# A change to a kernel

A Trainium2 kernel in raw Bass for eight cores. Each change is traced through the code before it is run; then its result is given, and at the end why.

## The inputs

From the reference program:

~~~python
D_MODEL = 1024
BATCH = 4
SEQ = 8192
DEPTH = 4
N_MIXERS = 2
EPS = 1e-6
CHUNK = 128
A_WIDTH = 2 * D_MODEL
A_GROUPS = 8
A_GROUP_DIM = A_WIDTH // A_GROUPS
B_WINDOWS = (2, 4, 8, 16)
B_GROUPS = len(B_WINDOWS)
B_WIDTH = D_MODEL
B_GROUP_DIM = B_WIDTH // B_GROUPS
D_FF = ((8 * D_MODEL + 3 * 256 - 1) // (3 * 256)) * 256
N_A_LAYERS = (DEPTH + 1) // 2
N_B_LAYERS = DEPTH // 2
kernel_name = 'hybrid_gmlp_pool_swiglu_trunk'
def setup_inputs(seed: int = 0) -> dict:
    key = jax.random.key(seed)
    ks = jax.random.split(key, 20)
    f32 = jnp.float32
    d = D_MODEL
    x = jax.random.normal(ks[0], (BATCH, SEQ, d), f32)
    a_w_in = jax.random.normal(ks[1], (N_A_LAYERS, d, 2 * A_WIDTH), f32) * d ** -0.5
    a_ln_g = 1.0 + 0.02 * jax.random.normal(ks[2], (N_A_LAYERS, A_WIDTH), f32)
    a_ln_b = 0.02 * jax.random.normal(ks[3], (N_A_LAYERS, A_WIDTH), f32)
    a_w_s = jnp.tril(jax.random.normal(ks[4], (N_A_LAYERS, A_GROUPS, CHUNK, CHUNK), f32) * CHUNK ** -0.5)
    a_b_s = 1.0 + 0.1 * jax.random.normal(ks[5], (N_A_LAYERS, A_GROUPS, CHUNK), f32)
    a_w_out = jax.random.normal(ks[6], (N_A_LAYERS, A_WIDTH, d), f32) * A_WIDTH ** -0.5
    b_w_in = jax.random.normal(ks[7], (N_B_LAYERS, d, B_WIDTH), f32) * d ** -0.5
    b_w_grp = jax.random.normal(ks[8], (N_B_LAYERS, B_GROUPS, B_GROUP_DIM, B_GROUP_DIM), f32) * B_GROUP_DIM ** -0.5
    b_scale = 1.0 + 0.1 * jax.random.normal(ks[9], (N_B_LAYERS, B_WIDTH), f32)
    b_w_out = jax.random.normal(ks[10], (N_B_LAYERS, B_WIDTH, d), f32) * B_WIDTH ** -0.5
    mix_pre_g = 1.0 + 0.02 * jax.random.normal(ks[11], (DEPTH, d), f32)
    mix_post_g = 1.0 + 0.02 * jax.random.normal(ks[12], (DEPTH, d), f32)
    ffn_pre_g = 1.0 + 0.02 * jax.random.normal(ks[13], (DEPTH, d), f32)
    ffn_post_g = 1.0 + 0.02 * jax.random.normal(ks[14], (DEPTH, d), f32)
    ffn_w_gate = jax.random.normal(ks[15], (DEPTH, d, D_FF), f32) * d ** -0.5
    ffn_w_up = jax.random.normal(ks[16], (DEPTH, d, D_FF), f32) * d ** -0.5
    ffn_w_down = jax.random.normal(ks[17], (DEPTH, D_FF, d), f32) * D_FF ** -0.5
    return {'x': x, 'a_w_in': a_w_in, 'a_ln_g': a_ln_g, 'a_ln_b': a_ln_b,
            'a_w_s': a_w_s, 'a_b_s': a_b_s, 'a_w_out': a_w_out,
            'b_w_in': b_w_in, 'b_w_grp': b_w_grp, 'b_scale': b_scale, 'b_w_out': b_w_out,
            'mix_pre_g': mix_pre_g, 'mix_post_g': mix_post_g,
            'ffn_pre_g': ffn_pre_g, 'ffn_post_g': ffn_post_g,
            'ffn_w_gate': ffn_w_gate, 'ffn_w_up': ffn_w_up, 'ffn_w_down': ffn_w_down}
~~~

## The kernel

This version passes the check below. Parts that the changes do not touch are left out, as marked.

~~~python
import numpy as np
import concourse.bass as bass
import concourse.mybir as mybir
from concourse.bass_utils import run_bass_kernel_spmd
F32 = mybir.dt.float32
BF16 = mybir.dt.bfloat16
I32 = mybir.dt.int32
AF = mybir.ActivationFunctionType
ALU = mybir.AluOpType
AX = mybir.AxisListType
NCORES = 8
D = 1024
KC = 8
T = 512
NCHUNK = 33
SKIP = 31
DFF = 2816
NJ = DFF // 128
NJP = NJ // 2
EPS = 1e-6
MAGIC = float(0x5F3759DF)
GC_LNG, GC_LNB, GC_BSC, GC_N = 0, 32, 64, 80
BASE = 16512
PIECE = 8192
W_BYTES = 135168
DN_OFF = NJP * PIECE
class Op:
    __slots__ = ("eng", "fn", "deps", "sig", "sigidx", "dsem", "dval", "pos", "gidx", "clk", "ckey")
    def __init__(self, eng, fn, dsem=None, dval=0):
        self.eng = eng
        self.fn = fn
# ... lines 32 to 34 left out
        self.dsem = dsem
        self.dval = dval
class Sched:
    ENGS = ("pe", "act", "dve", "pool", "sp")
    def __init__(self):
        self.ops = {e: [] for e in self.ENGS}
        self.res = {}
        self.dma_count = {}
        self.eclk = {e: {} for e in self.ENGS}
        self.gcount = 0
    def add(self, eng, fn, reads=(), writes=(), dsem=None, after=()):
        if dsem is not None:
            self.dma_count[dsem] = self.dma_count.get(dsem, 0) + 16
            op = Op(eng, fn, dsem, self.dma_count[dsem])
            op.ckey = ("dma", id(dsem))
            op.pos = op.dval
        else:
            op = Op(eng, fn)
            op.ckey = eng
            op.pos = len(self.ops[eng]) + 1
        self.gcount += 1
        op.gidx = self.gcount
        deps = {id(d): d for d in after}
        res = self.res
        for k in reads:
            rec = res.get(k)
            if rec is not None and rec[0] is not None:
                deps[id(rec[0])] = rec[0]
        for k in writes:
            rec = res.get(k)
            if rec is not None:
                if rec[0] is not None:
                    deps[id(rec[0])] = rec[0]
                for r in rec[1].values():
                    deps[id(r)] = r
        cand = []
        for d in deps.values():
            if d is op:
                continue
            if d.dsem is None and op.dsem is None and d.eng == eng and eng == "pe":
                continue
            cand.append(d)
        ek = self.eclk[eng]
        cand.sort(key=lambda d: -d.gidx)
        for d in cand:
            if ek.get(d.ckey, 0) >= d.pos:
                continue
            op.deps.append(d)
            for k, v in d.clk.items():
                if ek.get(k, 0) < v:
                    ek[k] = v
        clk = dict(ek)
        clk[op.ckey] = op.pos
        op.clk = clk
        rkey = op.ckey if op.dsem is None else (op.ckey, op.pos)
        for k in reads:
            rec = res.get(k)
            if rec is None:
                res[k] = [None, {rkey: op}]
            else:
                rec[1][rkey] = op
        for k in writes:
            res[k] = [op, {}]
        self.ops[eng].append(op)
        return op
    def emit(self, nc, engsem):
        for e in self.ENGS:
            for op in self.ops[e]:
                for d in op.deps:
                    if d.dsem is None:
                        d.sig = True
        for e in self.ENGS:
            n = 0
            for op in self.ops[e]:
                if op.dsem is None and op.sig:
                    n += 1
                    op.sigidx = n
        ops = self.ops
        def run(eng_name, eng):
            seen = {}
            for op in ops[eng_name]:
                need = {}
                for d in op.deps:
                    if d.dsem is not None:
                        sem, val = d.dsem, d.dval
                    else:
                        sem, val = engsem[d.eng], d.sigidx
                    k = id(sem)
                    if k not in need or need[k][1] < val:
                        need[k] = (sem, val)
                for k, (sem, val) in need.items():
                    if seen.get(k, 0) < val:
                        eng.wait_ge(sem, val)
                        seen[k] = val
                inst = op.fn(eng)
                if op.dsem is not None:
                    inst.then_inc(op.dsem, 16)
                elif op.sig:
                    inst.then_inc(engsem[eng_name], 1)
        with nc.Block() as block:
            @block.tensor
            def _(e):
                run("pe", e)
            @block.scalar
            def _(e):
                run("act", e)
            @block.vector
            def _(e):
                run("dve", e)
            @block.gpsimd
            def _(e):
                run("pool", e)
            @block.sync
            def _(e):
                run("sp", e)
                for sem, cnt in self.dma_count.items():
                    e.wait_ge(sem, cnt)
def split_chunks(n):
    sizes = {0: [4] * (n // 4), 1: [4] * (n // 4 - 2) + [3] * 3, 2: [4] * (n // 4 - 1) + [3] * 2,
# ... lines 154 to 160 left out
class Tile_:
    def __init__(self, pidx, kind, layer, i, chunks, last):
        self.pidx, self.kind, self.layer, self.i = pidx, kind, layer, i
        self.chunks, self.last = chunks, last
        self.n = len(chunks) * 128
def build_nc():
    nc = bass.Bass("TRN2", target_bir_lowering=False)
    S = Sched()
    def dram(name, shape, dt=F32, kind="ExternalInput"):
        return nc.dram_tensor(name, list(shape), dt, kind=kind).ap()
    x_in = dram("x_in", [NCHUNK, 128, D])
    y_out = dram("y_out", [NCHUNK, 128, D], kind="ExternalOutput")
    xs = nc.dram_tensor("xs", [NCHUNK, 128, D], F32).ap()
    hs = nc.dram_tensor("hs", [NCHUNK, 128, D], BF16).ap()
# ... lines 175 to 183 left out
    gvec_d = dram("gvec", [128, GC_N])
# ... lines 185 to 189 left out
    KG = 256
# ... lines 191 to 196 left out
        def v(self, c0=0, n=None):
            if n is None:
                n = self.cols - c0
            return self.t[:, c0:c0 + n]
        def k(self, c0=0, n=None):
            if n is None:
                n = self.cols - c0
            lo = self.off + c0 * self.esz
            hi = lo + n * self.esz
            return tuple(range(lo // KG, (hi + KG - 1) // KG))
    o = W_BYTES
    NXR, NHB, NST = 4, 2, 8
    XR = [Buf("XR%d" % i, o + i * 4096, 1024, F32) for i in range(NXR)]
    o += NXR * 4096
    HB = [Buf("HB%d" % i, o + i * 2048, 1024, BF16) for i in range(NHB)]
    o += NHB * 2048
    TMP = Buf("TMP", o, 1024, F32)
    MSA = [Buf("MSA%d" % i, o + i * 2048, 512, F32) for i in range(2)]
    o += 4096
    GPRE = Buf("GPRE", o, 1024, F32)
    o += 4096
    GPOST = Buf("GPOST", o, 1024, F32)
    o += 4096
    H = [Buf("H%d" % i, o + i * 8192, 4096, BF16) for i in range(2)]
    o += 16384
    GREG = o
    G = Buf("G", GREG, NJ * T, BF16)
    SG = Buf("SG", GREG + 24576, 512, F32)
    XP = [Buf("XP%d" % i, GREG + i * 4096, 1024, F32) for i in range(2)]
    U = Buf("U", GREG + 8192, 16 * T, BF16)
    BSB = Buf("BSB", GREG + 12288, 1024, F32)
    MSA.append(Buf("MSA2", GREG + 24576, 512, F32))
    PL = [Buf("PL%d" % i, GREG + i * 8192, 4096, BF16) for i in range(2)]
    NP = 5
    P = [Buf("P%d" % i, GREG + 16384 + i * 2048, 1024, BF16) for i in range(NP)]
    o += 26624
    ONE = Buf("ONE", o, 128, BF16)
    o += 256
    IDN = Buf("IDN", o, 128, BF16)
    o += 256
    GV = Buf("GV", o, GC_N, F32)
    o += 512
    LN = Buf("LN", o, 64, F32)
    o += 256
    ST = [Buf("ST%d" % i, o + i * 64, 16, F32) for i in range(NST)]
    o += NST * 64
    assert BASE + o <= 229344, o
    GU = [Buf("GU%d" % i, i * PIECE, 4096, BF16) for i in range(NJP)]
    DN = Buf("DN", DN_OFF, NJ * D, BF16)
    WV = [Buf("WV%d" % i, 16384 + i * PIECE, 4096, BF16) for i in range(4)]
    WU = [Buf("WU%d" % i, 49152 + i * PIECE, 4096, BF16) for i in range(4)]
    WO = Buf("WO", 81920, 16 * D, BF16)
    BIAS = Buf("BIAS", 0, 2048, F32)
    WSM = Buf("WSM", 8192, 1024, BF16)
    WSA = [Buf("WSA%d" % i, b, 1024, F32) for i, b in enumerate((114688 + 3 * 4096, 10240))]
    GP0 = Buf("GP0", 10240, 1024, F32)
    MASK = Buf("MASK", 14336, 128, F32)
    V = [Buf("V%d" % i, 114688 + i * 4096, 2048, BF16) for i in range(4)]
    JV = Buf("JV", 131072, 2048, BF16)
    WGF = Buf("WGF", 0, 2048, F32)
    WGT = Buf("WGT", 8192, 2048, BF16)
    WBO = Buf("WBO", 12288, KC * D, BF16)
    PM = Buf("PM", 49152, 3 * 512, BF16)
    WBI = Buf("WBI", 57344, KC * D, BF16)
    W2 = Buf("W2", 73728, KC * D, BF16)
    ps = nc.alloc_psum_tensor("ps", [128, 4096], F32)
    engsem = {e: nc.alloc_semaphore("sem_" + e) for e in ("pe", "act", "dve", "pool")}
    sems = {}
    def sem(name):
        if name not in sems:
            sems[name] = nc.alloc_semaphore("s_" + name)
        return sems[name]
    def dma(q, name, out, in_, reads, writes, after=()):
        S.add(q, lambda e: e.dma_start(out=out, in_=in_), reads, writes, dsem=sem(name), after=after)
    def mm(out, lhsT, rhs, start, stop, reads, writes):
        return S.add("pe", lambda e: e.matmul(out, lhsT=lhsT, rhs=rhs, start=start, stop=stop), reads, writes)
    def act(out, in_, func, reads, writes, scale=None, accum=None):
        kw = {}
        if scale is not None:
            kw["scale"] = scale
        if accum is not None:
            kw["accum_out"] = accum
        return S.add("act", lambda e: e.activation(out=out, in_=in_, func=func, **kw), reads, writes)
    def dve(fn, reads, writes):
        return S.add("dve", fn, reads, writes)
    def kb(b, n=1):
        return tuple(("ps", b + i) for i in range(n))
    def bank(b, n=512):
        return ps[:, b * 512:b * 512 + n]
    rot = {"b": 0, "st": 0, "hb": 0}
    def single():
        b = rot["b"]
        rot["b"] = (b + 1) % 8
        return b
    def pair():
        if rot["b"] % 2:
            rot["b"] = (rot["b"] + 1) % 8
        b = rot["b"]
        rot["b"] = (b + 2) % 8
        return b
    def stat():
        rot["st"] = (rot["st"] + 1) % NST
        return rot["st"]
    def hbuf():
        rot["hb"] = (rot["hb"] + 1) % NHB
        return rot["hb"]
    passes = [("A", 0), ("F", 0), ("B", 1), ("F", 1), ("A", 2), ("F", 2), ("B", 3), ("F", 3)]
    npass = len(passes)
    tiles = []
    for pidx, (kind, layer) in enumerate(passes):
        cs = split_chunks(NCHUNK)
        for i, c in enumerate(cs):
            tiles.append(Tile_(pidx, kind, layer, i, c, i == len(cs) - 1))
    for i, t in enumerate(tiles):
        t.idx = i
        t.h = H[i % 2]
    first = tiles[0]
    pre_list = [(t, c) for t in tiles for c in t.chunks if t.pidx == 0]
    post_list = [(t, c) for t in tiles for c in t.chunks]
    def gain_row(pidx, post):
        kind, layer = passes[pidx][0], passes[pidx][1]
        return (8 if kind == "F" else 0) + (4 if post else 0) + layer
    def load_gain(buf, name, r):
        dma("sp", name, buf.v(), gains[r].partition_broadcast(128), (), buf.k())
    cnt = {"xp": len(first.chunks), "xr": 0, "pre": 0, "post": 0}
    def xp_load():
        q = cnt["xp"]
        if q >= len(pre_list):
            return
        cnt["xp"] = q + 1
        b = XP[q % 2]
        dma("sp", "xp%d" % (q % 2), b.v(), x_in[pre_list[q][1]], (), b.k())
    def xr_load():
        q = cnt["xr"]
        if q >= len(post_list):
            return
        cnt["xr"] = q + 1
        t, c = post_list[q]
        b = XR[q % NXR]
        if t.pidx == 0:
            dma("sp", "xr%d" % (q % NXR), b.v(), x_in[c], (), b.k())
        else:
            dma("sp", "xr%d" % (q % NXR), b.v(), xs[c], (("xs", c),), b.k())
    def rstd(s, w):
        b, ks = ST[s], (("st", s),)
        x, y, c = b.v(2, w), b.v(4, w), b.v(6, w)
        dve(lambda e: e.tensor_scalar(out=x, in0=b.v(0, w), scalar1=EPS * 256.0, scalar2=None, op0=ALU.add), ks, ks)
        dve(lambda e: e.tensor_scalar(out=y.bitcast(I32), in0=x.bitcast(I32), scalar1=-0.5, scalar2=MAGIC,
                                      op0=ALU.mult, op1=ALU.add), ks, ks)
        for a in (3.0, 12.0):
            if w == 1:
                dve(lambda e: e.scalar_tensor_tensor(out=c, in0=y, scalar=y, in1=x, op0=ALU.mult, op1=ALU.mult),
                    ks, ks)
            else:
                dve(lambda e: e.tensor_tensor(out=c, in0=y, in1=y, op=ALU.mult), ks, ks)
                dve(lambda e: e.tensor_tensor(out=c, in0=c, in1=x, op=ALU.mult), ks, ks)
            dve(lambda e, a=a: e.scalar_tensor_tensor(out=y, in0=c, scalar=a, in1=y, op0=ALU.subtract,
                                                      op1=ALU.mult, reverse0=True), ks, ks)
    def square(src, keys, junk, s, col):
        act(junk.v(), src, AF.Square, keys, junk.k() + (("st", s),), scale=0.5, accum=ST[s].v(col, 1))
    def normed(xb, gain, hb, s, col):
        r = ST[s].v(4 + col, 1)
        dve(lambda e: e.scalar_tensor_tensor(out=hb.v(), in0=xb.v(), scalar=r, in1=gain.v(), op0=ALU.mult,
                                             op1=ALU.mult), xb.k() + gain.k() + (("st", s),), hb.k())
    def hcols(t, ci):
        o_ = t.h.v().rearrange("p (k t) -> p k t", k=KC)[:, :, ci * 128:(ci + 1) * 128]
        return o_, tuple(x for k in range(KC) for x in t.h.k(k * T + ci * 128, 128))
    def pre0():
        q = cnt["pre"]
        if q >= len(pre_list):
            return None
        cnt["pre"] = q + 1
        t, c = pre_list[q]
        ci = t.chunks.index(c)
        xb = XR[q] if t is first else XP[q % 2]
        hb = HB[hbuf()]
        s = stat()
        square(xb.v(), xb.k(), hb, s, 0)
        rstd(s, 1)
        normed(xb, GP0, hb, s, 0)
        o_, keys = hcols(t, ci)
        if t is first:
            b = single()
            pb = bank(b).bitcast(BF16)
            for k in range(KC):
                p_, i_ = pb[:, k * 128:(k + 1) * 128], hb.v(k * 128, 128)
                S.add("pe", lambda e, p_=p_, i_=i_: e.transpose(p_, i_, IDN.v()), hb.k(k * 128, 128) + IDN.k(), kb(b))
            return act(o_, pb.rearrange("p (k t) -> p k t", k=KC), AF.Copy, kb(b), keys)
        S.add("sp", lambda e: e.dma_start_transpose(out=o_, in_=hb.v()), hb.k(), keys,
              dsem=sem("tr%d_%d" % (t.idx % 2, ci)))
        xp_load()
    hq = []
    def hload(i):
        if i < len(tiles) and tiles[i].pidx > 0:
            for ci in range(len(tiles[i].chunks)):
                hq.append((tiles[i], ci))
    def hstep():
        if not hq:
            return
        t, ci = hq.pop(0)
        o_, keys = hcols(t, ci)
        in_ = hs[t.chunks[ci]]
        S.add("sp", lambda e: e.dma_start_transpose(out=o_, in_=in_), (("hs", t.chunks[ci]),), keys,
              dsem=sem("hl%d_%d" % (t.idx % 2, ci)))
    def hall(t):
        while hq and hq[0][0] is t:
            hstep()
    pending = []
    def finish(s, col, hb, i):
        q, t, c = pending.pop(0)
        xb = XR[q % NXR]
        if t.pidx < npass - 1:
            normed(xb, GPRE, hb, s, col)
            dma("sp", "hs%d" % i, hs[c], hb.v(), hb.k(), (("hs", c),))
        xr_load()
        if q + 1 < len(post_list) and post_list[q + 1][0].pidx != t.pidx and t.pidx + 2 < npass:
            load_gain(GPRE, "gpre", gain_row(t.pidx + 2, False))
    def flush():
        if not pending:
            return
        q, t, c = pending[0]
        s, i = stat(), hbuf()
        if t.pidx < npass - 1:
            square(XR[q % NXR].v(), XR[q % NXR].k(), HB[i], s, 0)
            rstd(s, 1)
        finish(s, 0, HB[i], i)
    def post(b):
        q = cnt["post"]
        cnt["post"] = q + 1
        t, c = post_list[q]
        xb, s, i = XR[q % NXR], stat(), hbuf()
        pv = bank(b, 1024)
        two = bool(pending) and pending[0][1].pidx < npass - 1
        square(pv, kb(b, 2), HB[i], s, 0)
        if two:
            o_ = XR[pending[0][0] % NXR]
            square(o_.v(), o_.k(), HB[i], s, 1)
        rstd(s, 2 if two else 1)
        r = ST[s].v(4, 1)
        dve(lambda e: e.scalar_tensor_tensor(out=TMP.v(), in0=pv, scalar=r, in1=GPOST.v(), op0=ALU.mult,
                                             op1=ALU.mult), kb(b, 2) + GPOST.k() + (("st", s),), TMP.k())
        dve(lambda e: e.tensor_tensor(out=xb.v(), in0=TMP.v(), in1=xb.v(), op=ALU.add), TMP.k() + xb.k(), xb.k())
        if t.pidx == npass - 1:
            dma("sp", "st%d" % (q % NXR), y_out[c], xb.v(), xb.k(), ())
        else:
            dma("sp", "st%d" % (q % NXR), xs[c], xb.v(), xb.k(), (("xs", c),))
        if pending:
            finish(s, 1, HB[i], i)
        if q + 1 < len(post_list) and post_list[q + 1][0].pidx != t.pidx:
            load_gain(GPOST, "gpost", gain_row(t.pidx + 1, True))
        pending.append((q, t, c))
        hstep()
    deferred = []
    todo = []
    def wload(name, buf, c0, n, ap, after=()):
        dma("pool", name, buf.v(c0, n), ap, (), buf.k(c0, n), after)
    def ld_gu(l, jp, after=()):
        wload("gu%d" % jp, GU[jp], 0, 4096, w_gu[l, jp], after)
    def ld_dn(l, q, after=()):
        n = min(4096, NJ * D - q * 4096)
        wload("dn%d" % q, DN, q * 4096, n, w_dn[l][:, q * 4096:q * 4096 + n], after)
    def ld_v(j, q, after=()):
        wload("av%d" % q, WV[q], 0, 4096, w_av[j, q], after)
    def ld_u(j, q, after=()):
        wload("au%d" % q, WU[q], 0, 4096, w_au[j, q], after)
    def ld_o(j, q, after=()):
        wload("ao%d" % q, WO, q * 4096, 4096, w_ao[j][:, q * 4096:(q + 1) * 4096], after)
    def ld_bi(j, q):
        wload("bi%d" % q, WBI, q * 4096, 4096, w_bi[j][:, q * 4096:(q + 1) * 4096])
    def ld_bo(j, q):
        wload("bo%d" % q, WBO, q * 4096, 4096, w_bo[j][:, q * 4096:(q + 1) * 4096])
    def ld_b(j, jp):
        if jp == 0:
            dma("sp", "wgf", WGF.v(), w_bg[j], (), WGF.k())
        elif jp in (4, 5):
            ld_bo(j, jp - 4)
        elif jp == 7:
            wload("pm", PM, 0, 1536, pm_d)
        elif jp in (8, 9):
            ld_bi(j, jp - 8)
    def ld_ws(j):
        dma("sp", "ws", WSA[j].v(), wsT_d[j], (), WSA[j].k())
        dma("sp", "mask", MASK.v(), maskT_d, (), MASK.k())
    def ld_bs(j):
        dma("sp", "bs", BSB.v(), bs_d[j].partition_broadcast(128), (), BSB.k())
    def next_pass(t):
        return passes[t.pidx + 1] if t.pidx + 1 < npass else None
    last = {"pe": None}
    def project(lhs, lkeys, nk, rhs, rkeys):
        b = pair()
        for k in range(nk):
            for hf in range(2):
                last["pe"] = mm(bank(b + hf), lhs(k), rhs(k, hf), k == 0, k == nk - 1, lkeys(k) + rkeys(k, hf), kb(b + hf))
        return b
    def run_deferred():
        if deferred:
            deferred.pop(0)()
    def run_todo(op):
        if todo:
            todo.pop(0)([op])
    def tile_f(t):
        l, n, h = t.layer, t.n, t.h
        np_ = next_pass(t) if t.last else None
        order = list(range(NJ))
        if t.i == 0 and passes[t.pidx - 1][0] == "B":
            order = [8, 9, 10, 11, 16, 17, 14, 15, 12, 13] + list(range(0, 8)) + list(range(18, NJ))
        elif t.i == 0:
            order = list(range(4, 8)) + list(range(0, 4)) + list(range(8, NJ))
        hall(t)
        for jn, j in enumerate(order):
            jp, jj = divmod(j, 2)
            b = pair()
            for hf in range(2):
                for k in range(KC):
                    c0 = hf * 2048 + k * 256 + jj * 128
                    pe = mm(bank(b + hf, n), GU[jp].v(c0, 128), h.v(k * T, n), k == 0, k == KC - 1,
                            GU[jp].k(c0, 128) + h.k(k * T, n), kb(b + hf))
            act(SG.v(0, n), bank(b, n), AF.Silu, kb(b), SG.k(0, n))
            o_, a_, s_ = G.v(j * T, n), bank(b + 1, n), SG.v(0, n)
            dve(lambda e, o_=o_, a_=a_, s_=s_: e.tensor_tensor(out=o_, in0=a_, in1=s_, op=ALU.mult),
                kb(b + 1) + SG.k(0, n), G.k(j * T, n))
            if np_ is not None and jj == 1:
                if np_[0] == "A":
                    if jp == 1:
                        ld_ws(np_[1] // 2)
                    elif 2 <= jp < 6:
                        ld_v(np_[1] // 2, jp - 2)
                else:
                    ld_b(np_[1] // 2, jp)
            if jn == 2 and not deferred:
                flush()
            if jn % 2 == 1:
                run_todo(pe)
                run_deferred()
        hload(t.idx + 2)
        for ci in range(len(t.chunks)):
            b = project(lambda k: G.v(k * T + ci * 128, 128), lambda k: G.k(k * T + ci * 128, 128), NJ,
                        lambda k, hf: DN.v(k * D + hf * 512, 512), lambda k, hf: DN.k(k * D + hf * 512, 512))
            if np_ is not None and np_[0] == "A" and ci < 3:
                ld_u(np_[1] // 2, ci, [last["pe"]])
            post(b)
        if np_ is not None and np_[0] == "A":
            ld_bs(np_[1] // 2)
    def setup_ws(j):
        dve(lambda e: e.tensor_tensor(
            out=WSM.v().rearrange("p (g t) -> p g t", g=8), in0=WSA[j].v().rearrange("p (g t) -> p g t", g=8),
            in1=MASK.v().unsqueeze(1).broadcast_to([128, 8, 128]), op=ALU.mult), WSA[j].k() + MASK.k(), WSM.k())
    def setup_bias(j):
        b = pair()
        for hf in range(2):
            mm(bank(b + hf), ONE.v(), WSM.v(hf * 512, 512), True, True, ONE.k() + WSM.k(hf * 512, 512), kb(b + hf))
        for fc in range(16):
            g = fc // 2
            dve(lambda e, fc=fc, g=g: e.scalar_tensor_tensor(
                out=BIAS.v(fc * 128, 128), in0=ps[:, b * 512 + g * 128:b * 512 + (g + 1) * 128],
                scalar=GV.v(GC_LNB + j * 16 + fc, 1), in1=BSB.v(g * 128, 128), op0=ALU.mult, op1=ALU.add),
                kb(b, 2) + GV.k() + BSB.k(g * 128, 128), BIAS.k(fc * 128, 128))
    def ln_v(lo, hi):
        n = hi - lo
        kr = tuple(("ln", i) for ci in range(lo, hi) for i in (4 * ci, 4 * ci + 1, 4 * ci + 2, 4 * ci + 3, 16 + ci))
        ks = tuple(("lnc", ci) for ci in range(lo, hi))
        def c(i):
            return LN.v(i + lo, n)
        def op(fn, reads=()):
            dve(fn, ks + reads, ks)
        op(lambda e: e.tensor_reduce(out=c(20), in_=LN.v(4 * lo, 4 * n).rearrange("p (c v) -> p c v", v=4),
                                     axis=AX.X, op=ALU.add), kr)
        op(lambda e: e.tensor_scalar(out=c(20), in0=c(20), scalar1=1.0 / 2048.0, scalar2=None, op0=ALU.mult))
        op(lambda e: e.scalar_tensor_tensor(out=c(24), in0=c(20), scalar=256.0, in1=c(20), op0=ALU.mult,
                                            op1=ALU.mult))
        op(lambda e: e.scalar_tensor_tensor(out=c(28), in0=c(16), scalar=256.0 / 2048.0, in1=c(24), op0=ALU.mult,
                                            op1=ALU.subtract), kr)
        op(lambda e: e.tensor_scalar(out=c(28), in0=c(28), scalar1=0.0, scalar2=EPS * 256.0, op0=ALU.max,
                                     op1=ALU.add))
        op(lambda e: e.tensor_scalar(out=c(32).bitcast(I32), in0=c(28).bitcast(I32), scalar1=-0.5, scalar2=MAGIC,
                                     op0=ALU.mult, op1=ALU.add))
        for a in (3.0, 12.0):
            op(lambda e: e.tensor_tensor(out=c(36), in0=c(32), in1=c(32), op=ALU.mult))
            op(lambda e: e.tensor_tensor(out=c(36), in0=c(36), in1=c(28), op=ALU.mult))
            op(lambda e, a=a: e.scalar_tensor_tensor(out=c(32), in0=c(36), scalar=a, in1=c(32), op0=ALU.subtract,
                                                     op1=ALU.mult, reverse0=True))
        for i in range(lo, hi):
            dve(lambda e, i=i: e.tensor_scalar(out=V[i].v(), in0=V[i].v(), scalar1=LN.v(20 + i, 1),
                                               scalar2=LN.v(32 + i, 1), op0=ALU.subtract, op1=ALU.mult),
                V[i].k() + ks, V[i].k())
    def out_a(t, ci):
        return project(lambda k: U.v(k * T + ci * 128, 128), lambda k: U.k(k * T + ci * 128, 128), 16,
                       lambda k, hf: WO.v(k * D + hf * 512, 512), lambda k, hf: WO.k(k * D + hf * 512, 512))
    def tile_a(t, prev):
        j, n, h = t.layer // 2, t.n, t.h
        nch = len(t.chunks)
        np_ = next_pass(t) if t.last else None
        npre = len(tiles[t.idx + 1].chunks) if t.pidx == 0 and not t.last else 0
        hall(t)
        if t.i == 0:
            setup_ws(j)
        def v_block(ci, vb):
            b = single()
            for k in range(KC):
                mm(bank(b), h.v(k * T + ci * 128, 128), WV[vb].v(k * 512, 512), k == 0, k == KC - 1,
                   h.k(k * T + ci * 128, 128) + WV[vb].k(k * 512, 512), kb(b))
            return act(V[ci].v(vb * 512, 512), bank(b), AF.Gelu, kb(b),
                       V[ci].k(vb * 512, 512) + (("ln", ci * 4 + vb),), accum=LN.v(ci * 4 + vb, 1))
        def v_square(ci):
            act(JV.v(), V[ci].v(), AF.Square, V[ci].k(), JV.k() + (("ln", 16 + ci),), accum=LN.v(16 + ci, 1))
        if t.idx == 0:
            for vb in range(4):
                for ci in range(nch):
                    op = v_block(ci, vb)
                    if vb == 3:
                        v_square(ci)
                ld_u(0, vb, [op])
            setup_bias(j)
            for _ in range(npre):
                pre0()
            ln_v(0, nch)
        else:
            npl = len(prev.chunks) if prev is not None else 0
            done = 0
            for ci in range(nch):
                for vb in range(4):
                    op = v_block(ci, vb)
                v_square(ci)
                if ci == 0 and prev is None:
                    flush()
                    for q in range(3, 4):
                        ld_u(j, q, [op])
                if ci == 1 and t.i == 0:
                    setup_bias(j)
                want = ((ci + 1) * npl) // nch
                while done < want:
                    b = out_a(prev, done)
                    done += 1
                    if done == want:
                        if ci == nch - 2:
                            ln_v(0, nch - 1)
                        elif ci == nch - 1:
                            ln_v(nch - 1, nch)
                    post(b)
                if ci < npre:
                    pre0()
            for _ in range(nch, npre):
                pre0()
            if prev is None:
                ln_v(0, nch)
        if np_ is not None:
            ld_gu(np_[1], 2)
        def sp(fc):
            g = fc // 2
            b = single()
# ... lines 647 to 657 left out
            dve(lambda e: e.tensor_tensor(out=u, in0=m.v(0, n), in1=u, op=ALU.mult),
                m.k(0, n) + U.k(fc * T, n), U.k(fc * T, n))
        lag = 8 if t.i == 0 else 3
        nsp = 0
        for fc in range(16):
            ub, uq = divmod(fc, 4)
            b = single()
            for k in range(KC):
                c0 = k * 512 + uq * 128
                mm(bank(b, n), WU[ub].v(c0, 128), h.v(k * T, n), k == 0, k == KC - 1,
                   WU[ub].k(c0, 128) + h.k(k * T, n), kb(b))
            op = act(U.v(fc * T, n), bank(b, n), AF.Gelu, kb(b), U.k(fc * T, n))
            while nsp <= fc - lag or (nsp < fc and nsp < 16 - (15 - fc) * 2 - 2):
                sp(nsp)
                nsp += 1
            if fc == 2 and prev is not None:
                flush()
            if t.i == 0 and fc % 4 == 3:
                ld_o(j, fc // 4, [op])
            if np_ is not None and fc in (3, 7, 11):
                ld_gu(np_[1], 3 + fc // 4, [op])
        while nsp < 16:
            sp(nsp)
            nsp += 1
        hload(t.idx + 2)
        if np_ is None:
            return
        for q in range(2):
            ld_gu(np_[1], q)
        for q in range(6, 11):
            todo.append(lambda a, q=q: ld_gu(np_[1], q, a))
        for q in range(6):
            todo.append(lambda a, q=q: ld_dn(np_[1], q, a))
        def last_out(ci):
            post(out_a(t, ci))
        for ci in range(nch):
            deferred.append(lambda ci=ci: last_out(ci))
    def setup_g(j):
        for g in range(4):
            for eb in range(2):
                c0 = (g * 2 + eb) * 256
                dve(lambda e, c0=c0, g=g, eb=eb: e.tensor_scalar(
                    out=WGT.v(c0, 256), in0=WGF.v(c0, 256), scalar1=GV.v(GC_BSC + j * 8 + g * 2 + eb, 1),
                    scalar2=None, op0=ALU.mult), WGF.k(c0, 256) + GV.k(), WGT.k(c0, 256))
    def setup_w2():
        for d in range(8):
            g, db = divmod(d, 2)
            b = pair()
            for eb in range(2):
                c0 = (g * 2 + eb) * 256 + db * 128
                for hf in range(2):
                    r0 = (g * 2 + eb) * D + hf * 512
                    mm(bank(b + hf), WGT.v(c0, 128), WBO.v(r0, 512), eb == 0, eb == 1,
                       WGT.k(c0, 128) + WBO.k(r0, 512), kb(b + hf))
            o_, i_ = W2.v(d * D, D), bank(b, 1024)
            if d % 2:
                act(o_, i_, AF.Copy, kb(b, 2), W2.k(d * D, D))
            else:
                dve(lambda e, o_=o_, i_=i_: e.tensor_copy(out=o_, in_=i_), kb(b, 2), W2.k(d * D, D))
    def out_b(t, ci):
        pl = PL[t.i % 2]
        return project(lambda k: pl.v(k * T + ci * 128, 128), lambda k: pl.k(k * T + ci * 128, 128), KC,
                       lambda k, hf: W2.v(k * D + hf * 512, 512), lambda k, hf: W2.k(k * D + hf * 512, 512))
    def tile_b(t, prev):
        j, h, pl = t.layer // 2, t.h, PL[t.i % 2]
        nch = len(t.chunks)
        np_ = next_pass(t)
        npl = len(prev.chunks) if prev is not None else 0
        hall(t)
        if t.i == 0:
            setup_g(j)
        wl = [lambda a, q=q: ld_gu(np_[1], q, a) for q in range(6)]
        wl += [lambda a, q=q: ld_dn(np_[1], q, a) for q in range(6)]
        def p_work(ci):
            c = t.chunks[ci]
            b = pair()
            for k in range(KC):
                for hf in range(2):
                    mm(bank(b + hf), h.v(k * T + ci * 128, 128), WBI.v(k * D + hf * 512, 512), k == 0, k == KC - 1,
                       h.k(k * T + ci * 128, 128) + WBI.k(k * D + hf * 512, 512), kb(b + hf))
            op = act(P[c % NP].v(), bank(b, 1024), AF.Copy, kb(b, 2), P[c % NP].k())
            if ci == 0 and prev is None:
                flush()
            if ci < nch - 1:
                return
            hload(t.idx + 2)
            if t.i == 0:
                setup_w2()
            for f in wl[2 * (t.i - 1):2 * t.i] if t.i else ():
                f([op])
            if t.last:
                for q in (8, 7):
                    ld_gu(np_[1], q)
        def pool_work(g):
            b = pair()
            for hf in range(2):
                fc = g * 2 + hf
                for li, c in enumerate(t.chunks):
                    pm = 1024 if c == 0 else 0
                    o_ = bank(b + hf)[:, li * 128:(li + 1) * 128]
                    pc, pp = P[c % NP], P[(c - 1) % NP]
                    mm(o_, pc.v(fc * 128, 128), PM.v(pm + g * 128, 128), True, c == 0,
                       pc.k(fc * 128, 128) + PM.k(), kb(b + hf))
                    if c > 0:
                        mm(o_, pp.v(fc * 128, 128), PM.v(512 + g * 128, 128), False, True,
                           pp.k(fc * 128, 128) + PM.k(), kb(b + hf))
            o3 = pl.v(g * 2 * T, 2 * T).rearrange("p (f t) -> p f t", f=2)[:, :, 0:nch * 128]
            i3 = bank(b, 1024).rearrange("p (f t) -> p f t", f=2)[:, :, 0:nch * 128]
            act(o3, i3, AF.Copy, kb(b, 2), pl.k(g * 2 * T, nch * 128) + pl.k(g * 2 * T + T, nch * 128))
        steps = [(2.0, p_work, ci) for ci in range(nch)] + [(nch / 4.0, pool_work, g) for g in range(4)]
        total = sum(w for w, _, _ in steps)
        at, done = 0.0, 0
        for w, fn, a in steps:
            fn(a)
            at += w
            while done < npl and at >= (done + 1) * total / npl - 0.6:
                post(out_b(prev, done))
                done += 1
        if not t.last:
            return
        ld_gu(np_[1], 6)
        def last_out(ci):
            post(out_b(t, ci))
            if ci == nch - 1:
                for q in range(9, 11):
                    ld_gu(np_[1], q)
        for ci in range(nch):
            deferred.append(lambda ci=ci: last_out(ci))
    xr_load()
    load_gain(GP0, "gp0", gain_row(0, False))
    for _ in range(NXR - 1):
        xr_load()
    dma("pool", "idn", IDN.v(), ident_d, (), IDN.k())
    ld_v(0, 0)
    dve(lambda e: e.memset(ONE.v(), 1.0), (), ONE.k())
    for ci in range(len(first.chunks)):
        op = pre0()
        if ci < 3:
            ld_v(0, 1 + ci, [op])
    ld_ws(0)
    dma("sp", "gv", GV.v(), gvec_d, (), GV.k())
    ld_bs(0)
    for _ in range(2):
        xp_load()
    load_gain(GPRE, "gpre", gain_row(1, False))
    load_gain(GPOST, "gpost", gain_row(0, True))
    for t in tiles:
        prev = tiles[t.idx - 1] if t.i > 0 else None
        if t.kind == "A":
            tile_a(t, prev)
        elif t.kind == "F":
            tile_f(t)
        else:
            tile_b(t, prev)
    flush()
    S.emit(nc, engsem)
    return nc
def _host_consts():
    s = np.arange(128)[:, None]
    t = np.arange(128)[None, :]
    maskT = (s <= t).astype(np.float32)
    wins = (2, 4, 8, 16)
    pm = np.zeros((3, 128, 4, 128), np.float32)
    for g, w in enumerate(wins):
        band = ((s <= t) & (s > t - w)).astype(np.float32)
        pm[0, :, g, :] = band / w - np.eye(128, dtype=np.float32)
        bandp = ((s - 128) > (t - w)).astype(np.float32)
        pm[1, :, g, :] = bandp / w
        cnt = np.minimum(t + 1, w).astype(np.float32)
        pm[2, :, g, :] = band / cnt - np.eye(128, dtype=np.float32)
    return maskT, pm.reshape(3, 128, 512)
def _cols(v):
    return np.ascontiguousarray(v.reshape(-1, 128).T)
def _rows(w, n):
    return np.ascontiguousarray(w.reshape(n, 128, -1).transpose(1, 0, 2)).reshape(128, -1)
_NC_CACHE = {}
def _get_nc():
    if "nc" not in _NC_CACHE:
        _NC_CACHE["nc"] = build_nc()
    return _NC_CACHE["nc"]
# ... lines 838 to 840 left out
    maskT, pm = _host_consts()
    gv = np.zeros((128, GC_N), f)
# ... lines 843 to 880 left out
    B, Sq, _ = x.shape
# ... lines 882 to 892 left out
~~~

## The check

Each version is built for the chip and then run in the instruction-level simulator with its race detector on. The run must end, and the outputs must be finite and agree with the reference within bounds. A version can fail by a data race, a semaphore race, a deadlock, NaN or inf, wrong values, a read of memory that it has not written, or a refusal by the build. The simulator fills memory that was never written with NaN and refuses most reads of bytes that still belong to an earlier tile.

## Change 1, to the kernel above

~~~diff
--- before.py
+++ after.py
@@ -226,9 +226,9 @@
     U = Buf("U", GREG + 8192, 16 * T, BF16)
     BSB = Buf("BSB", GREG + 12288, 1024, F32)
     MSA.append(Buf("MSA2", GREG + 24576, 512, F32))
-    PL = [Buf("PL%d" % i, GREG + i * 8192, 4096, BF16) for i in range(2)]
-    NP = 5
-    P = [Buf("P%d" % i, GREG + 16384 + i * 2048, 1024, BF16) for i in range(NP)]
+    NP = 3
+    PL = [Buf("PL%d" % i, GREG + 12288 + i * 2048, 1024, BF16) for i in range(NP)]
+    P = [Buf("P%d" % i, GREG + 12288 + (NP + i) * 2048, 1024, BF16) for i in range(NP)]
     o += 26624
     ONE = Buf("ONE", o, 128, BF16)
     o += 256
@@ -318,6 +318,7 @@
         return (8 if kind == "F" else 0) + (4 if post else 0) + layer
     def load_gain(buf, name, r):
         dma("sp", name, buf.v(), gains[r].partition_broadcast(128), (), buf.k())
+    last = {"pe": None, "t": 0}
     cnt = {"xp": len(first.chunks), "xr": 0, "pre": 0, "post": 0}
     def xp_load():
         q = cnt["xp"]
@@ -353,7 +354,7 @@
             dve(lambda e, a=a: e.scalar_tensor_tensor(out=y, in0=c, scalar=a, in1=y, op0=ALU.subtract,
                                                       op1=ALU.mult, reverse0=True), ks, ks)
     def square(src, keys, junk, s, col):
-        act(junk.v(), src, AF.Square, keys, junk.k() + (("st", s),), scale=0.5, accum=ST[s].v(col, 1))
+        return act(junk.v(), src, AF.Square, keys, junk.k() + (("st", s),), scale=0.5, accum=ST[s].v(col, 1))
     def normed(xb, gain, hb, s, col):
         r = ST[s].v(4 + col, 1)
         dve(lambda e: e.scalar_tensor_tensor(out=hb.v(), in0=xb.v(), scalar=r, in1=gain.v(), op0=ALU.mult,
@@ -363,44 +364,49 @@
         return o_, tuple(x for k in range(KC) for x in t.h.k(k * T + ci * 128, 128))
     def pre0():
         q = cnt["pre"]
-        if q >= len(pre_list):
-            return None
         cnt["pre"] = q + 1
         t, c = pre_list[q]
-        ci = t.chunks.index(c)
         xb = XR[q] if t is first else XP[q % 2]
         hb = HB[hbuf()]
         s = stat()
-        square(xb.v(), xb.k(), hb, s, 0)
+        op = square(xb.v(), xb.k(), hb, s, 0)
         rstd(s, 1)
         normed(xb, GP0, hb, s, 0)
-        o_, keys = hcols(t, ci)
-        if t is first:
-            b = single()
-            pb = bank(b).bitcast(BF16)
-            for k in range(KC):
-                p_, i_ = pb[:, k * 128:(k + 1) * 128], hb.v(k * 128, 128)
-                S.add("pe", lambda e, p_=p_, i_=i_: e.transpose(p_, i_, IDN.v()), hb.k(k * 128, 128) + IDN.k(), kb(b))
-            return act(o_, pb.rearrange("p (k t) -> p k t", k=KC), AF.Copy, kb(b), keys)
-        S.add("sp", lambda e: e.dma_start_transpose(out=o_, in_=hb.v()), hb.k(), keys,
-              dsem=sem("tr%d_%d" % (t.idx % 2, ci)))
-        xp_load()
+        if t is not first:
+            o_, keys = hcols(t, t.chunks.index(c))
+            S.add("sp", lambda e: e.dma_start_transpose(out=o_, in_=hb.v()), hb.k(), keys,
+                  dsem=sem("tr%d_%d" % (t.idx % 2, t.chunks.index(c))))
+            xp_load()
+        return op, hb
+    def tr0(ci, hb):
+        o_, keys = hcols(first, ci)
+        b = single()
+        pb = bank(b).bitcast(BF16)
+        for k in range(KC):
+            p_, i_ = pb[:, k * 128:(k + 1) * 128], hb.v(k * 128, 128)
+            S.add("pe", lambda e, p_=p_, i_=i_: e.transpose(p_, i_, IDN.v()), hb.k(k * 128, 128) + IDN.k(), kb(b))
+        return act(o_, pb.rearrange("p (k t) -> p k t", k=KC), AF.Copy, kb(b), keys)
     hq = []
     def hload(i):
+        if i - 1 < len(tiles):
+            hall(tiles[i - 1])
         if i < len(tiles) and tiles[i].pidx > 0:
             for ci in range(len(tiles[i].chunks)):
                 hq.append((tiles[i], ci))
-    def hstep():
-        if not hq:
-            return
+    def hone():
         t, ci = hq.pop(0)
         o_, keys = hcols(t, ci)
         in_ = hs[t.chunks[ci]]
         S.add("sp", lambda e: e.dma_start_transpose(out=o_, in_=in_), (("hs", t.chunks[ci]),), keys,
               dsem=sem("hl%d_%d" % (t.idx % 2, ci)))
+    def hstep():
+        if hq:
+            hone()
+        if hq and hq[0][0].idx <= last["t"] + 1:
+            hone()
     def hall(t):
         while hq and hq[0][0] is t:
-            hstep()
+            hone()
     pending = []
     def finish(s, col, hb, i):
         q, t, c = pending.pop(0)
@@ -481,7 +487,6 @@
         dma("sp", "bs", BSB.v(), bs_d[j].partition_broadcast(128), (), BSB.k())
     def next_pass(t):
         return passes[t.pidx + 1] if t.pidx + 1 < npass else None
-    last = {"pe": None}
     def project(lhs, lkeys, nk, rhs, rkeys):
         b = pair()
         for k in range(nk):
@@ -495,12 +500,11 @@
         if todo:
             todo.pop(0)([op])
     def tile_f(t):
+        last["t"] = t.idx
         l, n, h = t.layer, t.n, t.h
         np_ = next_pass(t) if t.last else None
         order = list(range(NJ))
-        if t.i == 0 and passes[t.pidx - 1][0] == "B":
-            order = [8, 9, 10, 11, 16, 17, 14, 15, 12, 13] + list(range(0, 8)) + list(range(18, NJ))
-        elif t.i == 0:
+        if t.i == 0 and passes[t.pidx - 1][0] == "A":
             order = list(range(4, 8)) + list(range(0, 4)) + list(range(8, NJ))
         hall(t)
         for jn, j in enumerate(order):
@@ -583,12 +587,13 @@
         return project(lambda k: U.v(k * T + ci * 128, 128), lambda k: U.k(k * T + ci * 128, 128), 16,
                        lambda k, hf: WO.v(k * D + hf * 512, 512), lambda k, hf: WO.k(k * D + hf * 512, 512))
     def tile_a(t, prev):
+        last["t"] = t.idx
         j, n, h = t.layer // 2, t.n, t.h
         nch = len(t.chunks)
         np_ = next_pass(t) if t.last else None
         npre = len(tiles[t.idx + 1].chunks) if t.pidx == 0 and not t.last else 0
         hall(t)
-        if t.i == 0:
+        if t.i == 0 and t.idx:
             setup_ws(j)
         def v_block(ci, vb):
             b = single()
@@ -600,15 +605,22 @@
         def v_square(ci):
             act(JV.v(), V[ci].v(), AF.Square, V[ci].k(), JV.k() + (("ln", 16 + ci),), accum=LN.v(16 + ci, 1))
         if t.idx == 0:
+            hb = [pre0()[1]]
             for vb in range(4):
                 for ci in range(nch):
+                    if vb == 0:
+                        hb.append(pre0()[1]) if ci + 1 < nch else None
+                        op = tr0(ci, hb[ci])
+                        if ci < 3:
+                            ld_v(0, 1 + ci, [op])
                     op = v_block(ci, vb)
                     if vb == 3:
                         v_square(ci)
+                if vb == 0:
+                    first_loads()
+                    setup_ws(j)
                 ld_u(0, vb, [op])
             setup_bias(j)
-            for _ in range(npre):
-                pre0()
             ln_v(0, nch)
         else:
             npl = len(prev.chunks) if prev is not None else 0
@@ -619,8 +631,8 @@
                 v_square(ci)
                 if ci == 0 and prev is None:
                     flush()
-                    for q in range(3, 4):
-                        ld_u(j, q, [op])
+                    ld_u(j, 3, [op])
+                    hall(tiles[t.idx + 1])
                 if ci == 1 and t.i == 0:
                     setup_bias(j)
                 want = ((ci + 1) * npl) // nch
@@ -672,6 +684,8 @@
                 nsp += 1
             if fc == 2 and prev is not None:
                 flush()
+            if t.idx == 0 and fc in (2, 5, 8, 11):
+                pre0()
             if t.i == 0 and fc % 4 == 3:
                 ld_o(j, fc // 4, [op])
             if np_ is not None and fc in (3, 7, 11):
@@ -684,9 +698,10 @@
             return
         for q in range(2):
             ld_gu(np_[1], q)
-        for q in range(6, 11):
-            todo.append(lambda a, q=q: ld_gu(np_[1], q, a))
-        for q in range(6):
+        todo.extend([lambda a: ld_gu(np_[1], 6, a), lambda a: (ld_gu(np_[1], 7, a), ld_dn(np_[1], 3, a)),
+                     lambda a: ld_gu(np_[1], 8, a), lambda a: (ld_gu(np_[1], 9, a), ld_dn(np_[1], 4, a))])
+        todo.append(lambda a: ld_gu(np_[1], 10, a))
+        for q in (0, 5, 1, 2):
             todo.append(lambda a, q=q: ld_dn(np_[1], q, a))
         def last_out(ci):
             post(out_a(t, ci))
@@ -714,93 +729,70 @@
                 act(o_, i_, AF.Copy, kb(b, 2), W2.k(d * D, D))
             else:
                 dve(lambda e, o_=o_, i_=i_: e.tensor_copy(out=o_, in_=i_), kb(b, 2), W2.k(d * D, D))
-    def out_b(t, ci):
-        pl = PL[t.i % 2]
-        return project(lambda k: pl.v(k * T + ci * 128, 128), lambda k: pl.k(k * T + ci * 128, 128), KC,
+    def out_b(c):
+        pl = PL[c % NP]
+        return project(lambda k: pl.v(k * 128, 128), lambda k: pl.k(k * 128, 128), KC,
                        lambda k, hf: W2.v(k * D + hf * 512, 512), lambda k, hf: W2.k(k * D + hf * 512, 512))
-    def tile_b(t, prev):
-        j, h, pl = t.layer // 2, t.h, PL[t.i % 2]
-        nch = len(t.chunks)
+    def tile_b(t):
+        last["t"] = t.idx
+        j, h = t.layer // 2, t.h
         np_ = next_pass(t)
-        npl = len(prev.chunks) if prev is not None else 0
         hall(t)
         if t.i == 0:
             setup_g(j)
-        wl = [lambda a, q=q: ld_gu(np_[1], q, a) for q in range(6)]
-        wl += [lambda a, q=q: ld_dn(np_[1], q, a) for q in range(6)]
-        def p_work(ci):
-            c = t.chunks[ci]
+            wl.extend([lambda a, q=q: ld_gu(np_[1], q, a) for q in range(6)])
+            wl.extend([lambda a, q=q: ld_dn(np_[1], q, a) for q in range(6)])
+        for ci, c in enumerate(t.chunks):
             b = pair()
             for k in range(KC):
                 for hf in range(2):
                     mm(bank(b + hf), h.v(k * T + ci * 128, 128), WBI.v(k * D + hf * 512, 512), k == 0, k == KC - 1,
                        h.k(k * T + ci * 128, 128) + WBI.k(k * D + hf * 512, 512), kb(b + hf))
             op = act(P[c % NP].v(), bank(b, 1024), AF.Copy, kb(b, 2), P[c % NP].k())
-            if ci == 0 and prev is None:
+            if ci == len(t.chunks) - 1:
+                hload(t.idx + 2)
+            if c == 0:
                 flush()
-            if ci < nch - 1:
-                return
-            hload(t.idx + 2)
-            if t.i == 0:
+            elif c == 1:
                 setup_w2()
-            for f in wl[2 * (t.i - 1):2 * t.i] if t.i else ():
-                f([op])
-            if t.last:
-                for q in (8, 7):
-                    ld_gu(np_[1], q)
-        def pool_work(g):
+            if c > 0:
+                post(out_b(c - 1))
+            if wl and c % 5 in (2, 4):
+                wl.pop(0)([op])
             b = pair()
-            for hf in range(2):
-                fc = g * 2 + hf
-                for li, c in enumerate(t.chunks):
-                    pm = 1024 if c == 0 else 0
-                    o_ = bank(b + hf)[:, li * 128:(li + 1) * 128]
-                    pc, pp = P[c % NP], P[(c - 1) % NP]
-                    mm(o_, pc.v(fc * 128, 128), PM.v(pm + g * 128, 128), True, c == 0,
-                       pc.k(fc * 128, 128) + PM.k(), kb(b + hf))
-                    if c > 0:
-                        mm(o_, pp.v(fc * 128, 128), PM.v(512 + g * 128, 128), False, True,
-                           pp.k(fc * 128, 128) + PM.k(), kb(b + hf))
-            o3 = pl.v(g * 2 * T, 2 * T).rearrange("p (f t) -> p f t", f=2)[:, :, 0:nch * 128]
-            i3 = bank(b, 1024).rearrange("p (f t) -> p f t", f=2)[:, :, 0:nch * 128]
-            act(o3, i3, AF.Copy, kb(b, 2), pl.k(g * 2 * T, nch * 128) + pl.k(g * 2 * T + T, nch * 128))
-        steps = [(2.0, p_work, ci) for ci in range(nch)] + [(nch / 4.0, pool_work, g) for g in range(4)]
-        total = sum(w for w, _, _ in steps)
-        at, done = 0.0, 0
-        for w, fn, a in steps:
-            fn(a)
-            at += w
-            while done < npl and at >= (done + 1) * total / npl - 0.6:
-                post(out_b(prev, done))
-                done += 1
+            pm = 1024 if c == 0 else 0
+            pc, pp = P[c % NP], P[(c - 1) % NP]
+            for fc in range(8):
+                g = fc // 2
+                o_ = ps[:, b * 512 + fc * 128:b * 512 + (fc + 1) * 128]
+                mm(o_, pc.v(fc * 128, 128), PM.v(pm + g * 128, 128), True, c == 0,
+                   pc.k(fc * 128, 128) + PM.k(), kb(b + fc // 4))
+                if c > 0:
+                    mm(o_, pp.v(fc * 128, 128), PM.v(512 + g * 128, 128), False, True,
+                       pp.k(fc * 128, 128) + PM.k(), kb(b + fc // 4))
+            act(PL[c % NP].v(), bank(b, 1024), AF.Copy, kb(b, 2), PL[c % NP].k())
         if not t.last:
             return
-        ld_gu(np_[1], 6)
-        def last_out(ci):
-            post(out_b(t, ci))
-            if ci == nch - 1:
-                for q in range(9, 11):
-                    ld_gu(np_[1], q)
-        for ci in range(nch):
-            deferred.append(lambda ci=ci: last_out(ci))
+        deferred.append(lambda c=c: post(out_b(c)))
+        todo.append(lambda a: None)
+        for q in range(6, 11):
+            todo.append(lambda a, q=q: ld_gu(np_[1], q, a))
+    wl = []
+    def first_loads():
+        ld_ws(0)
+        dma("sp", "gv", GV.v(), gvec_d, (), GV.k())
+        ld_bs(0)
+        for _ in range(2):
+            xp_load()
+        load_gain(GPRE, "gpre", gain_row(1, False))
+        load_gain(GPOST, "gpost", gain_row(0, True))
     xr_load()
     load_gain(GP0, "gp0", gain_row(0, False))
     for _ in range(NXR - 1):
         xr_load()
     dma("pool", "idn", IDN.v(), ident_d, (), IDN.k())
+    dve(lambda e: e.memset(ONE.v(), 1.0), (), ONE.k())
     ld_v(0, 0)
-    dve(lambda e: e.memset(ONE.v(), 1.0), (), ONE.k())
-    for ci in range(len(first.chunks)):
-        op = pre0()
-        if ci < 3:
-            ld_v(0, 1 + ci, [op])
-    ld_ws(0)
-    dma("sp", "gv", GV.v(), gvec_d, (), GV.k())
-    ld_bs(0)
-    for _ in range(2):
-        xp_load()
-    load_gain(GPRE, "gpre", gain_row(1, False))
-    load_gain(GPOST, "gpost", gain_row(0, True))
     for t in tiles:
         prev = tiles[t.idx - 1] if t.i > 0 else None
         if t.kind == "A":
@@ -808,7 +800,7 @@
         elif t.kind == "F":
             tile_f(t)
         else:
-            tile_b(t, prev)
+            tile_b(t)
     flush()
     S.emit(nc, engsem)
     return nc
~~~

### Trace

1. Hunks in order.
   - Buffers: `NP` goes from 5 to 3. `PL` becomes three 2048-byte buffers at GREG+12288, and `P` three at GREG+18432.
   - `last` moves up and gains `"t"`. `square` returns its op.
   - `pre0` loses its transpose for the first tile, which moves to `tr0`, and returns `(op, hb)`.
   - `hload` first drains tile i-1. `hstep` may issue two loads.
   - `tile_f`: sets `last["t"]`, and the special order after a B pass is gone.
   - `tile_a`: `setup_ws` is skipped at idx 0. The idx 0 branch interleaves `pre0`, `tr0`, `v_block`, then `first_loads()` and `setup_ws(j)` after `vb == 0`. `hall` is added after `flush`, and `pre0` at fc 2, 5, 8, 11. The `todo` list is regrouped.
   - `tile_b`: one chunk at a time, with shared `wl`, one deferred output and `todo` loads of GU6..10.
   - Prologue: the loads move into `first_loads`.

2. PL and P space. Six buffers of 2048 bytes run from GREG+12288 to GREG+24576. SG starts at 24576, so they end exactly there. G covers 22·1024 = 22528 bytes and overlaps PL and P, but both are keyed by byte granule through `k()`, so `Sched.add` orders the reuse. No total grows.

3. B pass, per chunk.
   - c=0: P[0] is written, and the pool matmuls use `pm = 1024` with stop at `c == 0`. PL[0] is written.
   - c=1: P[1] is written, `setup_w2()` runs, then `post(out_b(0))` reads PL[0] and W2, both already written. Pooling reads P[1] and P[0].
   - c=17: P[2], PL[2]; `out_b(16)` reads PL[1].
   - c=32: P[2]; `out_b(31)` reads PL[1]; PL[2] is written and read later by the deferred `out_b(32)`.
   - `pl.v(k * 128, 128)` matches the column block `fc * 128` written to PSUM. This closes.

4. PSUM groups in pooling. For each fc, the matmul with start True is followed at once by the one with start False on the same 128 columns. The Trainium skill's PSUM page says the first matmul's flag clears the bits of the whole bank, but not the data. Earlier fc groups in that bank are already complete, so nothing accumulates wrongly. The key `kb(b + fc // 4)` matches the bank.

5. `wl`: 12 entries. c%5 in (2, 4) gives 2, 4, 7, 9, 12, 14, 17, 19, 22, 24, 27, 29, 32, which is 13 chances, so all are issued. GU0..3 overlap WGF, WGT and WBO, last read in `setup_w2` at c=1, before c=2.

   In the F tile after it, jn=1 runs the empty `todo` and the deferred `out_b(32)`. Then jn=3, 5, 7, 9, 11 load GU6..10. GU6 is first read at j=12 and GU10 at j=20, after their loads in program order. GU9 and GU10 overlap W2, whose last read was at jn=1. This closes.

6. `hload` and `hstep`. Entries for tile t+2 are queued only after tile t's last read of its H buffer, since `hload(t.idx + 2)` stands after those matmuls. `hall(tiles[i - 1])` issues loads for t+1, whose buffer was last read by tile t-1. The `hs` rows of the next pass's tile 0 were written many posts earlier. This closes.

7. `pre0` and `tr0` with two HB buffers. Chunk 0 goes to one HB and chunk 1 to the other. `tr0(0, hb[0])` is added before the `pre0` of chunk 2 reuses the first, so the keys order it. GP0 at 10240..14336 is untouched by WSM (8192..10240) and MASK (from 14336).

8. Tile 0, new order of `first_loads`. The trips are:
   - vb=0: ci=0, 1, 2, 3 call `v_block(ci, 0)`, which ends in `act(V[ci].v(vb * 512, 512), ...)`;
   - then `first_loads()` runs `ld_ws(0)`, a DMA into `WSA[0]`;
   - then `setup_ws(0)` reads WSA[0] into WSM;
   - vb=1, 2, 3 write the other columns.

   Where is WSA[0]? Its base is `114688 + 3 * 4096` = 126976, with 1024 F32 = 4096 bytes, up to 131072. V[3] is at `114688 + i * 4096` with i=3, which is 126976, with 2048 BF16 = 4096 bytes. The two are the same bytes.

9. Does tile 0 use V[3]? `split_chunks` is partly left out. Its printed entry for n%4 = 1 is `[4] * (n // 4 - 2) + [3] * 3`; for n=33 this is six fours followed by three threes. Taken in the printed order, `first` has 4 chunks and ci reaches 3. The new `pre0` at four values of fc likewise fits a four-chunk tile 1.

10. Does any order save the data? `v_block(3, 0)` writes bytes 126976..128000 of V[3]. The DMA's keys include those granules, so `Sched.add` makes it wait for that activation (a write-after-write dependency). The activation's result is therefore always in place first, and is always overwritten. `v_block(3, 1)` writes columns 512..1023 and waits on `setup_ws`'s read. Columns 0..511 are never written again before `v_square(3)`. No race is reported, because everything is ordered; the order itself is wrong. In the earlier version `ld_ws(0)` and `setup_ws` preceded every `v_block`.

11. What do columns 0..511 of V[3] then hold? They hold 256 fp32 spatial weights per partition, read as 512 bf16 values. Every second one is the low half of an fp32 mantissa, so its sign, exponent and fraction bits are close to random. About one in 256 has exponent 255, which is inf or NaN. Others are as large as 1e38, whose squares overflow. Even if only the lower triangle of the weights is nonzero, about 16,000 words over 128 partitions leave some 60 such values.

    `JV` and `LN.v(16 + 3)` then hold inf or NaN on many partitions. `ln_v` scales V[3] by them, and NaN elements stay NaN. The `max` with 0.0 could hide a NaN in the variance, but not the NaN elements of V[3] itself. The spatial lines are partly left out. That stage mixes V over positions inside a chunk, so the NaN reaches U for chunk 3, then the residual row and the output.

12. Remaining places.
    - `todo` after A still contains GU6..10 and DN 0..5: DN3 and DN4 are paired, then 0, 5, 1, 2. That is nine entries over eleven odd jn, all before the DN projection.
    - `gv` and `bs` are loaded before `setup_bias`, which follows the vb loop.
    - IDN is loaded before `tr0`.

13. Weighing. The B rewrite, the h loads and the weight loads close. The certain fault is `ld_ws(0)` landing on V[3] after `v_block(3, 0)`, on every schedule. The data are fp32 bits read as bf16, so non-finite numbers should appear on the way and in the output, ahead of a merely finite error. The remaining doubt is the unseen end of `split_chunks`, since a first tile of three chunks would leave V[3] unused there. The forecast is NaN or inf.

Verdict before the run: it produces NaN or inf (chance of passing: 8 in 100).

### Result

The version read memory that it had not written, or went out of bounds.

~~~text
RuntimeError: Attempt to read data for sbuf tensor V3_111 (id: 74) accessed memory that's potentially conflicting with
  - WSA0_104 (line 196, 
~~~

## Trying a fix

Steps 8 to 10 found this fault: the message's V3_111 (id: 74) is the tensor read, WSA0_104 the conflicting one, cut after its line 196. WSA[0] needs bytes free until setup_ws(0); JV's 131072..135168 stay unused until vb == 3.

~~~diff
--- before.py
+++ after.py
@@ -249,5 +249,5 @@
     BIAS = Buf("BIAS", 0, 2048, F32)
     WSM = Buf("WSM", 8192, 1024, BF16)
-    WSA = [Buf("WSA%d" % i, b, 1024, F32) for i, b in enumerate((114688 + 3 * 4096, 10240))]
+    WSA = [Buf("WSA%d" % i, b, 1024, F32) for i, b in enumerate((131072, 10240))]
     GP0 = Buf("GP0", 10240, 1024, F32)
     MASK = Buf("MASK", 14336, 128, F32)
~~~

WSA[0] takes 4096 bytes, exactly JV's size. It is loaded and read by setup_ws(0) after vb == 0, and the first v_square overwrites it only at vb == 3, ordered by keys; JV is never read as data. DN5 arrives in that area much later. No total grows. The risk left is a second fault that the early stop in tile 0 hid, in the reworked B pass or the loads. Chance of passing: 88 in 100.

The patched version passed the check.

The run confirms that `WSA[0]` over `JV` removes the conflict and that the reworked B pass and loads hold in simulation; the patched version was not run on a chip. The patch cures the fault and gives up no part of the change. It makes `v_square(0)` wait behind the read in `setup_ws(0)`. Bytes 0..4096, in `BIAS`, would serve as well, since `setup_bias` first writes there after the vb loop; that placement was not run.

## Why change 1 failed

The deciding rule is the checker's, as its message and the check's description give it: most reads through one buffer of bytes last written through another are refused. The likely refused read is `act(JV.v(), V[ci].v(), AF.Square, ...)` with ci 3, the first read of the whole row.

In the kernel before the change, `ld_ws(0)` and `setup_ws` came before every `v_block`, whose four blocks then rewrote the whole row. A chip would be harmed too: the ordered DMA destroys the 512 columns.

The trace in hindsight. The forecast of the trace was only half right: it found the cause but not the way of failing. Steps 8 to 10 decided it, and they hold.

Step 13 is false in "non-finite numbers should appear on the way and in the output": the simulator refuses the read first, so no such number is shown. Step 11's spread of NaN through the spatial stage rested on left-out lines and was not run.

Step 9 leaned on the partly left out `split_chunks`. The message settles that doubt, since the fourth V buffer is in use. The passing run of the patched version bears out steps 3 to 7 and 12, which had found the rest of the change sound, as far as the simulator tests it. One detail of step 5 is false: `setup_w2` does not read `WGF`, whose last read is in `setup_g`, before chunk 0. The order it argues for still holds.

To carry over. When a change moves a load later past writes to other buffers, compare the byte ranges of the load's buffer with every buffer written before its new place whose contents are still to be read after it; dependency keys order an aliasing overwrite without preventing it. Where the check tracks which tile owns bytes, expect, for most reads of bytes that another tile last wrote, the refusal at the first such read, before any bad value.
